# A change to a kernel

A Trainium2 kernel in raw Bass for eight cores. Each change is traced through the code before it is run; then its result is given, and at the end why.

## The inputs

From the reference program:

~~~python
D_MODEL = 1024
BATCH = 1
SEQ = 512
DEPTH = 1
GDN_HEADS = 4
GDN_DK = 64
GDN_DV = 64
GDN_CONV = 4
GDN_CHUNK = 64
MOBA_HEADS = 4
MOBA_HD = 64
MOBA_BLOCK = 256
MOBA_TOPK = 3
MOBA_QCHUNK = 32
MLA_HEADS = 4
MLA_Q_LORA = 192
MLA_KV_LORA = 128
MLA_NOPE = 64
MLA_ROPE = 32
MLA_V = 64
MLA_QBLOCK = 128
ROPE_THETA = 10000.0
S5_GROUP = 16
S5_GROUPS = 16
S5_WIDTH = S5_GROUP * S5_GROUPS
S5_STATE = 64
D_FF = 2816
FFN_CONV = 3
EPS = 1e-6
GDN_W = GDN_HEADS * GDN_DV
MOBA_W = MOBA_HEADS * MOBA_HD
MLA_W = MLA_HEADS * MLA_V
D_MIX = GDN_W + MOBA_W + MLA_W + S5_WIDTH
SPLITS = (GDN_HEADS * GDN_DK, GDN_HEADS * GDN_DK, GDN_W, GDN_W, GDN_HEADS, GDN_HEADS,
          MOBA_W, MOBA_W, MOBA_W,
          MLA_Q_LORA, MLA_KV_LORA, MLA_ROPE,
          S5_WIDTH)
N_IN = sum(SPLITS)
kernel_name = 'hymba_style_hybrid_trunk'
~~~

The reference program's inputs, by name, type and shape, before any split over the cores:

~~~text
x: float32 [1, 512, 1024]
norm1_g: float32 [1, 1024]
w_in: float32 [1, 1024, 2408]
gdn_conv_w: float32 [1, 4, 768]
gdn_a_log: float32 [1, 4]
gdn_dt_bias: float32 [1, 4]
gdn_norm_g: float32 [1, 64]
mla_q_norm_g: float32 [1, 192]
mla_w_uq: float32 [1, 192, 384]
mla_kv_norm_g: float32 [1, 128]
mla_w_ukv: float32 [1, 128, 512]
s5_lam_re: float32 [1, 16, 64]
s5_lam_im: float32 [1, 16, 64]
s5_b_re: float32 [1, 16, 64, 16]
s5_b_im: float32 [1, 16, 64, 16]
s5_c_re: float32 [1, 16, 16, 64]
s5_c_im: float32 [1, 16, 16, 64]
s5_d: float32 [1, 16, 16]
s5_log_dt: float32 [1, 16]
s5_glu_w: float32 [1, 256, 256]
s5_glu_b: float32 [1, 256]
w_out: float32 [1, 1024, 1024]
norm2_g: float32 [1, 1024]
ffn_w_up: float32 [1, 1024, 5632]
ffn_conv_w: float32 [1, 3, 5632]
ffn_w_down: float32 [1, 2816, 1024]
final_norm_g: float32 [1024]
~~~

## The kernel

This version passes the check below. Parts that the changes do not touch are left out, as marked.

~~~python
import math
from contextlib import ExitStack
import numpy as np
import concourse.bass as bass
from concourse import mybir
F32 = mybir.dt.float32
BF16 = mybir.dt.bfloat16
ALU = mybir.AluOpType
ACT = mybir.ActivationFunctionType
AX = mybir.AxisListType
CORES = 8
RING = 3
STRIP = 64
P = 128
L = 512
OWN = L // CORES
HALO = 2
WIN = OWN + HALO
W0 = L - WIN
PAD = WIN
D = 1024
KD = D // P
H = 4
HD = 64
PAIRS = H // 2
CH = 64
NCH = L // CH
QC = 2
QT = QC * CH
CONV = 4
QW = QT + CONV
LEVELS = 6
QLORA, KVLORA, ROPE, MLA_QK = 192, 128, 32, 96
G, GW, NS = 16, 16, 64
ST = G * NS // P
PROBS = 3
BLK = 4
DFF = 2816
JF = DFF // P
UPG = JF // 2
EPS = 1e-6
BIG = 1e30
ROUND = 1.5 * 2.0 ** 23
TWO_PI = (6.28125, 1.9350051879882812e-3, 3.0199159819567529e-7)
A_Q, A_K, A_V, A_Z, A_A, A_B, M_Q, M_K, M_V, C_Q, C_KV, C_KR, S_U = (
    0, 256, 512, 768, 1024, 1028, 1032, 1288, 1544, 1800, 1992, 2120, 2152)
MIX_ORDER = [6, 7, 2, 3, 4, 5, 0, 1]
EARLY = (["mvA"], ["bt"], ["lt0", "lt1"])
FILL = ["mvB", "lt2", "lt3", "uA", "uB", "z 0", "mk0", "z 1", "mk1", "su", "cq", "horner 0", "bu 0",
        "css", "zm", "bu 1", "kvss", "cqn 0", "scan 0", "mlaq", "mlak0", "mlak1", "y 0", "gelu 0",
        "mlavA", "mlavB", "glu 0", "glu 1", "score 0", "score 1", "diag 0", "score 2", "diag 1"]
LEAD = 0
PACE = (0.0, 0.114, 0.339, 0.424, 0.552, 0.625, 0.714, 0.803, 1.0)
CONSTS = [("ident", P), ("zeros", HALO), ("istack", CH), ("blockones", P), ("dmask", CH), ("level", LEVELS * CH),
# ... lines 55 to 59 left out
    _at += _w
CONST_COLS = _at
VECS = [("n1", KD), ("n2", KD), ("conv", CONV * 6), ("qn", 2), ("kvn", 1), ("glub", 2), ("sd", 2), ("gn", 1), ("lre", ST),
        ("lim", ST), ("ldt", ST), ("dtb", 1), ("alog", 1), ("taps", 3 * 2 * JF), ("b", 2 * ST * GW), ("c", 2 * ST * GW)]
VO, _at = {}, 0
for _n, _w in VECS:
    VO[_n] = _at
    _at += _w
VEC_COLS = _at
UNIT = 4 * D
IN_UNITS = 6
U_TOK, U_LATE = 2, 5
U_OUT0 = IN_UNITS
U_FFN0 = U_OUT0 + 2
DPU = 4
DOWNS = -(-JF // DPU)
FFN_ORDER = [("up", 0), ("up", 1)]
for _n in range(DOWNS):
    FFN_ORDER += [("up", _g) for _g in (2 * _n + 2, 2 * _n + 3) if _g < UPG] + [("down", _n)]
UNITS = U_FFN0 + len(FFN_ORDER)
PIECE = 1024
WARM = 3
WUQ, WUKV, WGLU = 2 * D, 3 * D, 3 * D + 512
def constants(core):
    c = np.zeros((P, CONST_COLS), np.float32)
    def put(name, a):
        c[:a.shape[0], CO[name]:CO[name] + a.shape[1]] = a
    r = np.arange(P)
# ... lines 88 to 109 left out
    put("ropec", np.tile(np.concatenate([cos, cos]), (4, 1)))
    put("ropes", np.tile(np.concatenate([-sin, sin]), (4, 1)))
# ... lines 112 to 116 left out
def vectors(a):
    v = np.zeros((P, VEC_COLS), np.float32)
    def put(name, arr, row=0, col=0):
        v[row:row + arr.shape[0], VO[name] + col:VO[name] + col + arr.shape[1]] = arr
    put("n1", a["norm1_g"][0].reshape(KD, P).T)
# ... lines 122 to 128 left out
    put("gn", np.tile(a["gdn_norm_g"][0][:, None], (2, 1)))
    put("lre", a["s5_lam_re"][0].reshape(ST, P).T)
    put("lim", a["s5_lam_im"][0].reshape(ST, P).T)
    put("ldt", np.repeat(a["s5_log_dt"][0].reshape(ST, 2).T, NS, axis=0))
    put("dtb", a["gdn_dt_bias"][0][:, None], row=64)
    put("alog", a["gdn_a_log"][0][:, None])
    put("taps", a["ffn_conv_w"][0].reshape(3 * 2 * JF, P).T)
    for r, name in enumerate(("s5_b_re", "s5_b_im")):
        b = a[name][0].reshape(ST, 2, NS, GW).transpose(1, 2, 0, 3).reshape(P, ST * GW)
# ... lines 138 to 144 left out
    def cols(at, n, width=P):
        t = np.zeros((KD, P, width), np.float32)
        t[:, :, :n] = w_in[:, at:at + n].reshape(KD, P, n)
        return t.transpose(1, 0, 2).reshape(P, KD * width)
    misc = np.zeros((KD, P, P), np.float32)
    for at, col, n in ((0, C_KR, 32), (32, C_KR + 16, 16), (48, C_KR, 16), (64, A_A, 4), (96, A_B, 4)):
        misc[:, :, at:at + n] = w_in[:, col:col + n].reshape(KD, P, n)
    misc = misc.transpose(1, 0, 2).reshape(P, D)
# ... lines 153 to 179 left out
_INS = ["x", "norm1_g", "w_in", "gdn_conv_w", "gdn_a_log", "gdn_dt_bias", "gdn_norm_g", "mla_q_norm_g",
# ... lines 181 to 183 left out
def hybrid_core(nc, a):
    ctx = ExitStack()
    with ctx:
        def sb(name, shape, dt=F32):
            return ctx.enter_context(nc.sbuf_tensor(name, shape, dt))
        def sem(name):
            return ctx.enter_context(nc.semaphore(name))
        def sems(name):
            return [sem(f"{name}{p}") for p in range(PAIRS)]
# ... lines 193 to 197 left out
        fixed = sb("fixed", [P, 3])
        n1 = sb("n1", [P, KD])
        ones = sb("ones", [P, P])
        ident16 = sb("ident16", [WIN, WIN], BF16)
        mask16 = sb("mask16", [WIN, L], BF16)
        misc = sb("misc", [P, L])
        rows = sb("rows", [P, L])
        tok = sb("tok", [P, NCH, 4, 2])
        aneg = sb("aneg", [P, 1])
# ... lines 207 to 211 left out
        GDN = 4 * 2 * L + 3 * L + 2 * 2 * QT
# ... lines 213 to 217 left out
        mov = sb("mov", [P, BLK, 256])
        utok = sb("utok", [P, BLK, 256])
        ckv = sb("ckv", [P, L])
# ... lines 221 to 228 left out
        BC = 2 * ST * 2 * GW
# ... lines 230 to 254 left out
        def frame(k, first=0, n=L):
            return hT[:, k, PAD + first:PAD + first + n]
        blocks_of, stack_of = [], []
        for p in range(PAIRS):
# ... lines 259 to 265 left out
            BLOCKED = at
# ... lines 267 to 276 left out
            stack_of.append(s)
        k0_raw = stack_of[0]["U"].rearrange("p c i -> p (c i)")
        rA, rB = (mov[0:4].rearrange("p b n -> p (b n)")[:, L * n:L * n + L] for n in range(2))
        rC, rD = (utok[0:4].rearrange("p b n -> p (b n)")[:, L * n:L * n + L] for n in range(2))
        squares = s5buf[:, 0:KD * L].rearrange("p (k t) -> p k t", k=KD)
        power = s5buf[:, 0:S5T].rearrange("p (r s t) -> p r s t", r=2, s=ST)
        tmp = s5buf[:, S5T:S5T + 4 * ST * WIN]
# ... lines 284 to 300 left out
        FFN_SLOTS = [S_S5, S_S5BUF, U_LATE % RING, S_GDN, S_GDN + 1, S_GDN + 2, S_FRAME, U_OUT0 % RING,
                     (U_OUT0 + 1) % RING]
        ps = ctx.enter_context(nc.psum_tensor("ps", [P, 8 * L], F32))
        def bank(b, n=L, at=0):
            return ps[:, b * L + at:b * L + at + n]
        both_parts = ps[:, 4 * L:8 * L].rearrange("p (h q c a i) -> p h q c a i", h=2, q=PAIRS, c=NCH // 2, a=2)
        beta_k = utok[:].rearrange("p b n -> p (b n)").rearrange("p (c a i) -> p c a i", c=NCH, a=2)
        YT = ps[0:CH, 2 * L:4 * L].rearrange("p (c n) -> p c n", c=NCH)
        WB = ps[:, 2 * L:4 * L]
        s_x = [sem(f"frame_loaded{k}") for k in range(KD)]
        s_const, s_vec, s_win, s_gain, s_store = (sem(n) for n in (
            "constants_loaded", "vectors_loaded", "window_loaded", "gain_loaded", "stored"))
# ... lines 313 to 315 left out
        side_done, side_used = ({n: sem(f"{n}_{what}") for n in ("qss", "tok")} for what in ("in_psum", "used"))
# ... lines 317 to 323 left out
        conv0, silu_done, row_act, row_dve = (sem(n) for n in (
            "conv_first_tap", "silu_done", "rows_by_scalar", "rows_by_vector"))
# ... lines 326 to 329 left out
        K_NORMED, DECAY_ARG, BETA_K, LT_DONE, KW_KD_DONE, ATT_DONE, BETA_V = range(1, 8)
        K_SUMS, GAMMA, BETA, KK, KQ, V_TOKENS = range(1, 7)
        K_SQUARES, K_FACTOR, G_LAST, G_EXP, K_HALF, K_BLOCKS, DECAY = range(1, 8)
        U_W, W_T, TRANSITIONS, W_STATE, O_PS, O_T = range(1, 7)
        U_DONE, W_DONE, WT_DONE, PT_DONE, O_SQUARES, O_FACTOR = range(1, 7)
        V_NEW, O_SUMS, O_HALF, O_NORMED, MIXED = range(1, 6)
        qd_ready, vbd_ready, m1_ps, m1_ready, x_ready, yt_ps, invT_ready, m2_ps, kv_ps, state_ready = (sems(n) for n in (
            "qd_blocks", "v_blocks", "m1_ps", "m1_ready", "inverse", "inverse_transposed", "inverse_blocks", "m2_ps",
            "state_ps", "state_ready"))
        z_ready = sem("z_silu_ready")
# ... lines 340 to 357 left out
        x3_sq, x3_sum, x3_fac, y_ready = (sem(n) for n in ("x3_squares", "x3_sums", "x3_factor", "out_ready"))
        def C(name, w=None, lo=0, hi=P, off=0):
            return const[lo:hi, CO[name] + off:CO[name] + off + (w or dict(CONSTS)[name])]
        def V(name, col=0, n=1, lo=0, hi=P):
            return vec[lo:hi, VO[name] + col:VO[name] + col + n]
        ident, istack = C("ident"), C("istack")
        S = lambda k: s5p[:, k, :]
        def blocks(t, c):
            return t[:, c].rearrange("p a i -> p (a i)")
        def flat(t):
            return t.rearrange("p c i -> p (c i)")
        def half(t, e):
            return t[HD * e:HD * e + HD]
        def ps3(b, n=NCH, at=0):
            return bank(b, n * CH, at).rearrange("p (c i) -> p c i", c=n)
        PARTS = {n: 8 for n in ("misc", "k0", "v0", "k1", "v1", "ckv", "mk0", "mk1", "mvA", "mvB", "uA", "uB")}
        PARTS.update(q=2, su=2, zm=4, cq=2)
        SUB = {"misc": (0, 0), "k0": (0, 1), "v0": (0, 2), "k1": (0, 3), "v1": (1, 0), "q": (1, 1), "ckv": (1, 3),
               "mk0": (3, 0), "mk1": (3, 1), "su": (3, 2), "zm": (4, 0), "cq": (5, 0)}
        SILU = ["k0", "v0", "q", "k1", "v1"]
        SIDE = {"qss": 2, "tok": 3}
        def done(name):
            return (side_done[name], 1) if name in SIDE else (tile_done, TN[name] + 1)
        def used(name):
            return (side_used[name], 1) if name in SIDE else (tile_used[TN[name] % 2], TN[name] // 2 + 1)
        def tile_bank(name):
            return SIDE[name] if name in SIDE else TN[name] % 2
        slot_of = [u % RING if u < U_FFN0 else FFN_SLOTS[(u - U_FFN0) % len(FFN_SLOTS)] for u in range(UNITS)]
        turn = [slot_of[:u + 1].count(slot_of[u]) for u in range(UNITS)]
        def pieces_of(u):
            if u < U_FFN0:
                return [(piece, UNIT // len(slots[slot_of[u]]) * i) for i, piece in enumerate(slots[slot_of[u]])]
            n = UNIT if u < UNITS - 1 else D * (JF - DPU * (DOWNS - 1))
            return [(weights_at(u, at, PIECE), at) for at in range(0, n, PIECE)]
        def loaded(u):
            return slot_loaded[slot_of[u]], 16 * sum(len(pieces_of(v)) for v in range(u + 1) if slot_of[v] == slot_of[u])
        def slot(u):
            return slots[slot_of[u]][0]
        def weights_at(u, at, n):
            pieces = slots[slot_of[u]]
            piece, at = divmod(at, UNIT // len(pieces))
            return pieces[piece][:, at:at + n]
        def tile(name):
            return [("proj", (name, i)) for i in range(PARTS.get(name, 1))] + [("evac", name)]
        def steps(plan):
            out = []
            for name in plan:
                out += [(name.split()[0], int(name.split()[1]))] if " " in name else tile(name)
            return out
        def chain(p):
            levels = [(s, (p, l)) for l in range(1, LEVELS) for s in ("m1", "m2")]
            return ([("gkk", p), ("gkq", p), ("gv", p), ("m1", (p, 0))] + levels + [("yt", p), ("guw", p), ("gpt", p)]
                    + [("rec", (p, c)) for c in range(NCH - 1)] + [("gws", p), ("gfin", p), ("gout", p), ("gfac", p), ("gouT", p)])
        def woven(main, fill):
            out, n = [], 0
            for m, step in enumerate(main):
                out.append(step)
                part, rest = divmod((m + 1) / len(main) * (len(PACE) - 1), 1)
                part = int(part)
                share = PACE[part] + rest * (PACE[min(part + 1, len(PACE) - 1)] - PACE[part])
                upto = round(len(fill) * share)
                out += fill[n:upto]
                n = upto
            return out
        def side_by_side(first, second):
            out = []
            for m in range(max(len(first), len(second))):
                out += first[m:m + 1] + second[m:m + 1]
            return out
        ORDER = [("rms", 0)] + tile("misc")[:8] + [("s5coef", 0), ("rmssum", 0), ("evac", "misc"), ("norm", 0)]
        ORDER += tile("k0") + tile("v0") + [("s5tab", 0)] + tile("q")
        ORDER += [("silu", "k0"), ("silu", "v0"), ("silu", "q")] + tile("k1") + tile("v1")[:8]
        ORDER += [("rows", 0), ("gnorm", 0)] + tile("qss")[:1] + tile("ckv")[:4] + [("evac", "v1"), ("rows", 1)]
        ORDER += tile("ckv")[4:8] + tile("tok") + [("gates", 0), ("evac", "qss"), ("evac", "ckv")]
        c0, c1 = chain(0), chain(1)
        ORDER += [c0[0], ("silu", "k1"), ("silu", "v1")] + steps(EARLY[0]) + [c0[1]] + steps(EARLY[1])
        ORDER += [c0[2], ("gnorm", 1)] + steps(EARLY[2]) + [c0[3], ("gates", 1)]
        fill = steps(FILL)
        for u in range(2 * H):
# ... lines 437 to 450 left out
        OUTS = [arg for step, arg in ORDER if step == "out"]
        TILES = [arg for step, arg in ORDER if step == "evac" and arg not in SIDE]
        TN = {n: i for i, n in enumerate(TILES)}
        UNIT_FREE = {0: [done("k1")], 1: [done("ckv")], 2: [done("uB")], 3: [done("su")], 4: [done("zm")],
# ... lines 455 to 459 left out
        def slot_free(u):
            if turn[u] > 1:
                return UNIT_FREE[max(v for v in range(u) if slot_of[v] == slot_of[u])]
            first = {S_FRAME: [(pv_done, 2 * H)], S_S5: [(y_ps, 1)], S_S5BUF: [(y_ps, 1)]}
            first.update({S_GDN + n: [(late_dve[p], MIXED) for p in range(PAIRS)] for n in range(3)})
            return first.get(slot_of[u], [])
        def head_of(u):
            return u // H, u % H
        SCALE = (HD ** -0.5, MLA_QK ** -0.5)
# ... lines 469 to 471 left out
        for step, arg in ORDER:
# ... lines 473 to 515 left out
        def _(pe):
            def mm(out, lhsT, rhs, start=True, stop=True):
                return pe.matmul(out, lhsT, rhs, start=start, stop=stop)
            def strips(out, lhsT, rhs, start=True, stop=True):
                for at in range(0, lhsT.shape[-1], STRIP):
                    ins = mm(out[at:at + STRIP], lhsT[:, at:at + STRIP], rhs, start, stop)
                return ins
            def weights_of(name):
                if name in ("misc", "k0", "v0"):
                    pe.wait_ge(first_loaded[SUB[name][1]], 16)
                elif name in SUB:
                    pe.wait_ge(*loaded(SUB[name][0]))
                elif name in ("mvA", "mvB", "uA", "uB"):
                    pe.wait_ge(*loaded(U_TOK))
            def project(name, i):
# ... lines 531 to 559 left out
                    pe.wait_ge(qsq, 1)
                    ins = mm(bank(b, PAIRS * QT), C("blockones"), gqs[:].rearrange("p a t -> p (a t)"))
                elif name == "tok":
                    pe.wait_ge(row_act, 6)
                    pe.wait_ge(row_dve, 3)
                    for c in range(NCH):
                        for e in range(2):
                            ins = mm(ps[64 * e:64 * e + 64, b * L + 8 * c:b * L + 8 * c + 8],
# ... lines 568 to 583 left out
                elif name == "kvss":
                    pe.wait_ge(*used("ckv"))
                    ins = mm(bank(b), ones[:], kvs[:])
                elif name == "mlaq":
# ... lines 588 to 604 left out
            def inverse_transposed(p, l, key):
                s = stack_of[p]
                pe.wait_ge(x_ready[p], l + 1)
                if wide_free[key]:
                    pe.wait_ge(*wide_free[key])
                for c in range(NCH):
                    ins = pe.transpose(YT[:, c, :], s["X"][:, c], ident)
                ins.then_inc(yt_ps[p], 1)
            def col(p, c, w=CH, at=0):
                return bank(4 + p, w, at + w * c)
            mixed = {6: (s5mix, 1), 7: (s5mix, 2), 0: (late_dve[0], MIXED), 1: (late_dve[1], MIXED)}
            mixed.update({2 + pr: (attmix, pr + 1) for pr in range(4)})
            for step, arg in ORDER:
# ... lines 618 to 622 left out
                elif step == "rmssum":
                    pe.wait_ge(sq_added, KD - 1)
                    mm(bank(7), ones[:], squares[:, 0]).then_inc(rms_ps, 1)
                elif step == "proj":
                    project(*arg)
                elif step == "gnorm":
                    p = arg
                    pe.wait_ge(s_const, 16)
                    pe.wait_ge(pre_act[p], K_SQUARES)
                    mm(bank(4 + p), C("blockones"), flat(stack_of[p]["U"])).then_inc(pre_ps[p], 1)
                elif step == "gates":
                    p = arg
                    pe.wait_ge(row_dve, 3)
                    mm(bank(6 + p), C("selbc", P, lo=0, hi=4, off=P * p), rows[0:4, :]).then_inc(pre_ps[p], 1)
                    pe.wait_ge(pre_act[p], K_FACTOR)
                    mm(bank(4 + p), C("selbc", P, lo=32, hi=36, off=P * p), rows[32:36, :]).then_inc(pre_ps[p], 1)
                elif step == "gkk":
                    p = arg
                    b, s = blocks_of[p], stack_of[p]
# ... lines 642 to 664 left out
                        ins = strips(col(p, c), blocks(blocks_of[p]["V"], c), istack)
# ... lines 666 to 853 left out
            def up_group(g, u):
                pe.wait_ge(*loaded(u))
                if g == 1:
                    pe.wait_ge(row_diag, 1)
                    mm(bank(6, WIN), ones[0:WIN], diag[:, 0]).then_inc(row_ps, 1)
                if g >= 2:
                    pe.wait_ge(up_scaled, g - 1)
                for m in range(4):
                    for k in range(KD):
                        ins = strips(bank(4 + g % 2, WIN, WIN * m), weights_at(u, L * k + P * m, P), h2T[:, k],
                                     k == 0, k == KD - 1)
                ins.then_inc(up_done, 1)
            def halves(lhsT, rhs, start, stop):
                for hf in range(2):
                    ins = mm(bank(0)[OWN * hf:OWN * hf + OWN], lhsT, rhs[hf], start, stop)
                return ins
            def down_part(n, u):
                pe.wait_ge(*loaded(u))
                if n == 0:
                    halves(C("ident", OWN, hi=WIN, off=HALO), [x2[:, L * hf:L * hf + L] for hf in range(2)], True, False)
                for j in range(DPU * n, min(DPU * n + DPU, JF)):
                    if j % 2 == 0:
                        pe.wait_ge(g_ready, j // 2 + 1)
                    ins = halves(g_all[:, j], [weights_at(u, D * (j % DPU) + L * hf, L) for hf in range(2)], False,
                                 j == JF - 1)
                ins.then_inc(down_done, 1)
# ... lines 880 to 886 left out
        def _(act):
            chain_n = [0]
            def link(ins):
                chain_n[0] += 1
                ins.then_inc(act_step, 1)
                act.wait_ge(act_step, chain_n[0])
            def use_ln_exp():
                act.preload_act_table_set("natural_log_exp_and_others")
            use_ln_exp()
            act.wait_ge(cleared, 5)
            def inverse_blocks(p):
                for e in range(2):
                    act.activation(half(blocks_of[p]["Y"], e)[:, :, e, :], YT[:, :, CH * e:CH * e + CH],
                                   ACT.Copy).then_inc(invT_ready[p], 1)
            conv_n, mask_done = 0, False
            for step, arg in ORDER:
                if step == "s5coef":
                    act.wait_ge(s_vec, 16)
                    act.activation(S(2), V("ldt", n=ST), ACT.Exp).then_inc(s5_act, 1)
                    act.wait_ge(s5_dve, 1)
                    act.activation(S(9), S(3), ACT.Exp).then_inc(s5_act, 1)
                elif step == "rms":
                    for k in range(KD):
                        act.wait_ge(s_x[k], 16)
                        act.activation(squares[:, k], frame(k), ACT.Square).then_inc(sq_ready, 1)
                elif step == "rmssum":
                    act.wait_ge(rms_ps, 1)
                    link(act.activation(rstd[:], bank(7), ACT.Ln, scale=1.0 / D, bias=fixed[:, 0:1]))
                    act.activation(rstd[:], rstd[:], ACT.Exp, scale=-0.5).then_inc(rstd_ready, 1)
                    act.wait_ge(s_const, 16)
                    act.activation(ident16[:], C("ident", WIN, hi=WIN), ACT.Copy).then_inc(masks16, 1)
                    act.activation(mask16[:], C("mask", hi=WIN), ACT.Copy).then_inc(masks16, 1)
                elif step == "s5tab":
                    act.wait_ge(rms_ps, 1)
                    for s in range(ST):
                        ins = act.activation(power[:, 1, s], C("steps"), ACT.Exp, scale=s5p[:, 3, s:s + 1])
                    ins.then_inc(mag_ready, 1)
                    act.wait_ge(s5_dve, 2)
                    act.activation(S(7), S(6), ACT.Sin).then_inc(s5_act, 1)
                    act.activation(S(8), S(16), ACT.Sin).then_inc(s5_act, 1)
                elif step == "evac":
                    name = arg
                    b = tile_bank(name)
# ... lines 930 to 934 left out
                    if name == "k0":
                        act.wait_ge(*used(name))
                        act.activation(gk[0], k0_raw, ACT.Copy, scale=V("conv", 6 * 3 + 2)).then_inc(conv0, 1)
                    elif name in ("v0", "k1", "v1"):
                        p, j = int(name[1]), "qkv".index(name[0])
                        act.activation((gk if j == 1 else gv)[p], bank(b), ACT.Copy,
                                       scale=V("conv", 6 * 3 + 2 * j + p)).then_inc(conv0, 1)
                    elif name == "q":
                        for p in range(PAIRS):
                            act.activation(gq[:, p], bank(b, QT, QW * p + CONV), ACT.Copy,
                                           scale=V("conv", 6 * 3 + p)).then_inc(conv0, 1)
                    elif name == "qss":
                        act.wait_ge(*done(name))
                        link(act.activation(gqs[:].rearrange("p a t -> p (a t)"), bank(b, PAIRS * QT), ACT.Ln,
                                            bias=fixed[:, 0:1]))
                        act.activation(gqs[:].rearrange("p a t -> p (a t)"), gqs[:].rearrange("p a t -> p (a t)"), ACT.Exp,
                                       scale=-0.5, bias=fixed[:, 1:2]).then_inc(free, 1)
                    elif name == "bt":
                        act.activation(bt.rearrange("p r f n -> p (r f n)"), bank(b), ACT.Copy).then_inc(free, 1)
                    elif name[:2] == "lt":
                        r, s0 = divmod(4 * int(name[2]), ST)
                        act.activation(power[:, r, s0:s0 + 4].rearrange("p s n -> p (s n)"), bank(b), ACT.Copy).then_inc(free, 1)
                    elif name in ("mvA", "mvB"):
                        if name == "mvA":
                            act.wait_ge(row_dve, 3)
                        m = 2 * (name == "mvB")
                        act.activation(mov[:, m:m + 2].rearrange("p m n -> p (m n)"), bank(b), ACT.Copy).then_inc(free, 1)
                    elif name in ("uA", "uB"):
                        act.wait_ge(pre_ps[PAIRS - 1], KK)
# ... lines 964 to 982 left out
                    elif name == "css":
                        act.activation(cqs[:, 0], bank(b, WIN), ACT.Ln, scale=1.0 / QLORA, bias=fixed[:, 0:1]).then_inc(free, 1)
                        act.wait_ge(*used(name))
                        act.activation(cqs[:, 0], cqs[:, 0], ACT.Exp, scale=-0.5).then_inc(cq_fac, 1)
                    elif name == "kvss":
                        act.activation(kvs[:], bank(b), ACT.Ln, scale=1.0 / KVLORA, bias=fixed[:, 0:1]).then_inc(free, 1)
                        act.wait_ge(*used(name))
                        act.activation(kvs[:], kvs[:], ACT.Exp, scale=-0.5).then_inc(kv_fac, 1)
                    elif name == "mlaq":
                        for h in range(H):
# ... lines 993 to 1014 left out
                        act.activation(gqs[:].rearrange("p a t -> p (a t)"), t, ACT.Square).then_inc(qsq, 1)
                elif step == "rows" and arg == 0:
                    act.wait_ge(*used("misc"))
                    act.activation(rA, misc[64:68, :], ACT.Identity, bias=V("dtb", lo=64, hi=68)).then_inc(row_act, 1)
                    act.activation(rC, misc[96:100, :], ACT.Tanh, scale=0.5).then_inc(row_act, 1)
                    act.wait_ge(row_act, 1)
                    link(act.activation(rB, rA, ACT.Abs))
                    use_ln_exp()
                    act.activation(aneg[0:4], V("alog", hi=4), ACT.Exp).then_inc(row_act, 1)
                    link(act.activation(rB, rB, ACT.Exp, scale=-1.0))
                    act.activation(rB, rB, ACT.Ln, bias=fixed[0:4, 2:3]).then_inc(row_act, 1)
                elif step == "rows":
                    act.wait_ge(row_dve, 2)
                    act.activation(rB, rows[0:4, :], ACT.Exp).then_inc(row_act, 1)
                    act.activation(rows[96:100, :], rD, ACT.Exp).then_inc(row_act, 1)
                elif step == "gnorm":
                    p = arg
                    t = flat(stack_of[p]["U"])
                    if p:
                        use_ln_exp()
                    act.wait_ge(silu_done, SILU.index(f"k{p}") + 1)
                    act.activation(t, gk[p], ACT.Square).then_inc(pre_act[p], 1)
                    act.wait_ge(pre_ps[p], K_SUMS)
                    link(act.activation(t, bank(4 + p), ACT.Ln, bias=fixed[:, 0:1]))
                    act.activation(t, t, ACT.Exp, scale=-0.5).then_inc(pre_act[p], 1)
                elif step == "gates":
                    p = arg
                    b, s = blocks_of[p], stack_of[p]
                    act.wait_ge(pre_ps[p], GAMMA)
                    act.activation(glast[p][:], ps3(6 + p)[:, :, CH - 1], ACT.Exp).then_inc(pre_act[p], 1)
                    act.activation(expg[p][:], bank(6 + p, QT, L - QT), ACT.Exp).then_inc(pre_act[p], 1)
                    act.wait_ge(pre_dve[p], K_NORMED)
                    act.wait_ge(blocks_clear, 2)
# ... lines 1048 to 1050 left out
                    act.wait_ge(pre_dve[p], DECAY_ARG)
                    act.activation(flat(s["DT"]), flat(s["DT"]), ACT.Exp).then_inc(pre_act[p], 1)
                elif step in ("m1", "yt"):
                    p, l = (arg, LEVELS) if step == "yt" else arg
# ... lines 1055 to 1057 left out
                elif step == "guw":
                    p = arg
                    act.wait_ge(late_ps[p], U_W)
                    act.activation(flat(stack_of[p]["U"]), bank(4 + p), ACT.Copy).then_inc(late_act[p], 1)
                    act.activation(blocks_of[p]["W"].rearrange("p c a i -> p (c a i)"), WB, ACT.Copy,
                                   scale=-1.0).then_inc(late_act[p], 1)
# ... lines 1064 to 1127 left out
            def tile_of(g, m):
                return m // 2 * JF + 2 * g + m % 2
# ... lines 1130 to 1135 left out
                                   scale=V("taps", 2 * 2 * JF + tile_of(g, m))).then_inc(up_tap, 1)
# ... lines 1137 to 1145 left out
        def _(dve):
            chain_n = [0]
            def link(ins):
                chain_n[0] += 1
                ins.then_inc(dve_step, 1)
                dve.wait_ge(dve_step, chain_n[0])
            def taps(dst, b, at, col, name):
                for tap, back in ((2, 1), (1, 2), (0, 3)):
                    n = dst.shape[1]
                    skip = max(0, back - at)
                    src = k0_raw[:, 0:n - skip] if name == "k0" else bank(b, n - skip, at + skip - back)
                    ins = dve.scalar_tensor_tensor(dst[:, skip:], src,
                                                   V("conv", 6 * tap + col), dst[:, skip:], ALU.mult, ALU.add)
                    if back < 3:
                        link(ins)
                return ins
            def tokc(q, p, e=None):
                v = tok[:] if e is None else tok[64 * e:64 * e + 64]
                return v[:, :, q, p:p + 1].broadcast_to([P if e is None else 64, NCH, CH])
            conv_n = 0
            for step, arg in ORDER:
                if step == "s5coef":
                    dve.wait_ge(s_vec, 16)
                    dve.tensor_scalar(S(0), V("lre", n=ST), -1e-4, None, ALU.min)
                    link(dve.tensor_copy(S(1), V("lim", n=ST)))
# ... lines 1171 to 1180 left out
                    link(dve.scalar_tensor_tensor(S(16), S(6), -1.0, S(6), ALU.mult, ALU.max))
                    dve.tensor_scalar(S(16), S(16), -1.0, math.pi / 2, ALU.mult, ALU.add).then_inc(s5_dve, 1)
                    link(dve.tensor_tensor(S(12), S(0), S(0), ALU.mult))
                    link(dve.tensor_tensor(S(13), S(1), S(1), ALU.mult))
                    link(dve.tensor_tensor(S(12), S(12), S(13), ALU.add))
                    link(dve.reciprocal(S(13), S(12)))
                elif step == "rms":
                    dve.wait_ge(s_n1, 16)
                    for k in range(KD):
                        dve.wait_ge(sq_ready, k + 1)
                        dve.tensor_scalar(frame(k), frame(k), n1[:, k:k + 1], None, ALU.mult).then_inc(gained, 1)
                        if k > 1:
                            dve.wait_ge(sq_added, k - 1)
                        if k:
                            dve.tensor_tensor(squares[:, 0], squares[:, 0], squares[:, k], ALU.add).then_inc(sq_added, 1)
                elif step == "norm":
                    for k in range(KD):
                        if k < KD - 1:
                            dve.wait_ge(raw_used, k + 1)
                        else:
                            dve.wait_ge(*done("k0"))
                        dve.tensor_tensor(frame(k), frame(k), rstd[:], ALU.mult).then_inc(h_ready, 1)
                elif step == "s5tab":
                    dve.wait_ge(s5_act, 4)
                    link(dve.tensor_tensor(S(10), S(9), S(8), ALU.mult))
                    link(dve.tensor_tensor(S(11), S(9), S(7), ALU.mult))
# ... lines 1207 to 1223 left out
                    link(dve.tensor_tensor(bbar[:, 1], bbar[:, 1], bbar[:, 2], ALU.add))
                    dve.wait_ge(s_const, 16)
                    for r in range(2):
                        for g in range(2):
                            ins = dve.tensor_scalar(bbd[:, r, :, g, :], bbar[:, r], C("bmask", 1, off=g), None, ALU.mult)
                    ins.then_inc(bbd_ready, 1)
                elif step == "evac":
# ... lines 1231 to 1244 left out
                    elif name in ("v0", "k1", "v1"):
                        p, j = int(name[1]), "qkv".index(name[0])
                        conv_n += 1
                        dve.wait_ge(conv0, conv_n)
                        taps((gk if j == 1 else gv)[p], b, 0, 2 * j + p, name).then_inc(free, 1)
                    elif name == "q":
                        conv_n += PAIRS
# ... lines 1252 to 1258 left out
                    elif name == "tok":
                        dve.wait_ge(*done(name))
                        dve.tensor_copy(tok[:].rearrange("p c q r -> p (c q r)"), bank(b, 8 * NCH)).then_inc(free, 1)
                    elif name == "mlaq":
                        dve.wait_ge(q_copied, H)
# ... lines 1264 to 1270 left out
                        dve.tensor_tensor(ropet[0:32, 0], misc[0:32], C("ropec", hi=32), ALU.mult)
                        link(dve.tensor_tensor(ropet[0:32, 1], misc[32:64], C("ropes", lo=32, hi=64), ALU.mult))
                        dve.tensor_tensor(k96[HD:MLA_QK, 0], ropet[0:32, 0], ropet[0:32, 1], ALU.add).then_inc(krot, 1)
                elif step == "rows" and arg == 0:
                    dve.wait_ge(row_act, 4)
                    dve.wait_ge(cleared, 5)
                    link(dve.scalar_tensor_tensor(rA, rA, 0.0, rB, ALU.max, ALU.add))
                    link(dve.tensor_scalar(rA, rA, aneg[0:4], -1.0, ALU.mult, ALU.mult))
                    dve.tensor_tensor_scan(rows[0:4, :], C("scanmask", hi=4), rA, 0.0, ALU.mult, ALU.add).then_inc(row_dve, 1)
                    link(dve.tensor_scalar(rC, rC, 0.5, 0.5, ALU.mult, ALU.add))
                    dve.tensor_copy(rows[32:36, :], rC)
                    dve.wait_ge(row_dve, 1)
                    gam = rows[0:4, :].rearrange("p (c i) -> p c i", c=NCH)
                    dve.tensor_tensor(rD.rearrange("p (c i) -> p c i", c=NCH),
                                      gam[:, :, CH - 1:CH].broadcast_to([4, NCH, CH]), gam, ALU.subtract).then_inc(row_dve, 1)
                elif step == "rows":
                    dve.wait_ge(row_act, 5)
                    dve.tensor_tensor(rows[64:68, :], rC, rB, ALU.mult).then_inc(row_dve, 1)
                elif step == "gates":
                    p = arg
                    s = stack_of[p]
                    dve.wait_ge(pre_act[p], K_FACTOR)
                    dve.tensor_tensor(gk[p], gk[p], flat(s["U"]), ALU.mult).then_inc(pre_dve[p], 1)
                    dve.wait_ge(*used("tok"))
                    dve.wait_ge(pre_ps[p], GAMMA)
                    dve.wait_ge(pre_act[p], G_EXP)
                    link(dve.tensor_tensor(s["DT"], ps3(6 + p), tokc(0, p), ALU.subtract))
                    dve.scalar_tensor_tensor(s["DT"], s["DT"], 0.0, C("dmask").unsqueeze(1).broadcast_to([P, NCH, CH]),
                                             ALU.min, ALU.add).then_inc(pre_dve[p], 1)
                    dve.wait_ge(pre_dve[p], K_NORMED)
                    dve.wait_ge(pre_ps[p], BETA)
                    if p == 0:
                        dve.wait_ge(row_act, 6)
                        dve.wait_ge(row_dve, 3)
                    dve.tensor_tensor(beta_k[:, :, 0], gk[p].rearrange("p (c i) -> p c i", c=NCH), ps3(4 + p),
                                      ALU.mult).then_inc(pre_dve[p], 1)
                elif step == "gkk":
# ... lines 1308 to 1332 left out
                    dve.tensor_tensor(stack_of[p]["U"], ps3(4 + p), tokc(1, p), ALU.mult).then_inc(pre_dve[p], 1)
# ... lines 1334 to 1478 left out
        def _(pool):
            chain_n = [0]
            def link(ins):
                chain_n[0] += 1
                ins.then_inc(pool_step, 1)
                pool.wait_ge(pool_step, chain_n[0])
            def copy(out, src):
                return pool.tensor_scalar(out, src, 1.0, 0.0, ALU.mult, ALU.add)
# ... lines 1487 to 1501 left out
            for step, arg in ORDER:
# ... lines 1503 to 1527 left out
                elif step == "gates":
                    p = arg
                    if p == 0:
                        pool.wait_ge(s_const, 16)
                        pool.wait_ge(row_act, 6)
                        pool.wait_ge(row_dve, 3)
                        copy(beta_k[:, :, 1], istack.unsqueeze(1).broadcast_to([P, NCH, CH])).then_inc(identity_set, 1)
                    pool.wait_ge(pre_act[p], G_EXP)
                    pool.wait_ge(q_ready, 1)
# ... lines 1537 to 1597 left out
def kernel(**inputs):
# ... lines 1599 to 1610 left out
    aps = {n: nc.dram_tensor(n, arr.shape, F32, kind="ExternalInput").ap() for n, arr in maps[0].items()}
    aps["out"] = nc.dram_tensor("out", (OWN, D), F32, kind="ExternalOutput").ap()
# ... lines 1613 to 1616 left out
~~~

## The check

Each version is built for the chip and then run in the instruction-level simulator with its race detector on. The run must end, and the outputs must be finite and agree with the reference within bounds. A version can fail by a data race, a semaphore race, a deadlock, NaN or inf, wrong values, a read of memory that it has not written, or a refusal by the build. The simulator fills memory that was never written with NaN and refuses most reads of bytes that still belong to an earlier tile. The race detector takes semaphore waits and drains, with what follows from them, as order. Queue order serves between TensorE's matmuls and transposes, except in the row-tile case below; on another engine it does not order a compute instruction's write after an earlier compute instruction's read, whatever the distance. It also counts as data races, when nothing orders them, two engines on one PSUM bank and 32-partition quadrant, reads included; two matmuls from different row tiles of one tiling mode into one bank and quadrant; and two Pool instructions in which different Q7 cores both read or both write the same 16 partitions, the cores being counted from each operand's start partition. A wait on an engine's compute instruction covers its earlier compute instructions. Most reads of SBUF or PSUM bytes last written under another tensor's name are refused, padding included.

## Change 1, to the kernel above

~~~diff
--- before.py
+++ after.py
@@ -60,7 +60,7 @@
     _at += _w
 CONST_COLS = _at
 VECS = [("n1", KD), ("n2", KD), ("conv", CONV * 6), ("qn", 2), ("kvn", 1), ("glub", 2), ("sd", 2), ("gn", 1), ("lre", ST),
-        ("lim", ST), ("ldt", ST), ("dtb", 1), ("alog", 1), ("taps", 3 * 2 * JF), ("b", 2 * ST * GW), ("c", 2 * ST * GW)]
+        ("lim", ST), ("ldt", ST), ("dtb", 1), ("alog", 1), ("sign", 1), ("taps", 3 * 2 * JF), ("b", 2 * ST * GW), ("c", 2 * ST * GW)]
 VO, _at = {}, 0
 for _n, _w in VECS:
     VO[_n] = _at
@@ -131,7 +131,9 @@
     put("lim", a["s5_lam_im"][0].reshape(ST, P).T)
     put("ldt", np.repeat(a["s5_log_dt"][0].reshape(ST, 2).T, NS, axis=0))
     put("dtb", a["gdn_dt_bias"][0][:, None], row=64)
-    put("alog", a["gdn_a_log"][0][:, None])
+    put("alog", a["gdn_a_log"][0][:, None], row=64)
+    put("sign", np.ones((H, 1), np.float32), row=64)
+    put("sign", -np.ones((H, 1), np.float32), row=96)
     put("taps", a["ffn_conv_w"][0].reshape(3 * 2 * JF, P).T)
     for r, name in enumerate(("s5_b_re", "s5_b_im")):
         b = a[name][0].reshape(ST, 2, NS, GW).transpose(1, 2, 0, 3).reshape(P, ST * GW)
@@ -277,6 +279,7 @@
             stack_of.append(s)
         k0_raw = stack_of[0]["U"].rearrange("p c i -> p (c i)")
         rA, rB = (mov[0:4].rearrange("p b n -> p (b n)")[:, L * n:L * n + L] for n in range(2))
+        gate_arg, gate_log = (mov[0:100].rearrange("p b n -> p (b n)")[64:100, L * n:L * n + L] for n in range(2))
         rC, rD = (utok[0:4].rearrange("p b n -> p (b n)")[:, L * n:L * n + L] for n in range(2))
         squares = s5buf[:, 0:KD * L].rearrange("p (k t) -> p k t", k=KD)
         power = s5buf[:, 0:S5T].rearrange("p (r s t) -> p r s t", r=2, s=ST)
@@ -333,6 +336,7 @@
         U_W, W_T, TRANSITIONS, W_STATE, O_PS, O_T = range(1, 7)
         U_DONE, W_DONE, WT_DONE, PT_DONE, O_SQUARES, O_FACTOR = range(1, 7)
         V_NEW, O_SUMS, O_HALF, O_NORMED, MIXED = range(1, 6)
+        GATE_LOGS, GAMMAS, LAST_LESS_GAMMA, BETA_DECAY = range(1, 5)
         qd_ready, vbd_ready, m1_ps, m1_ready, x_ready, yt_ps, invT_ready, m2_ps, kv_ps, state_ready = (sems(n) for n in (
             "qd_blocks", "v_blocks", "m1_ps", "m1_ready", "inverse", "inverse_transposed", "inverse_blocks", "m2_ps",
             "state_ps", "state_ready"))
@@ -424,13 +428,13 @@
             for m in range(max(len(first), len(second))):
                 out += first[m:m + 1] + second[m:m + 1]
             return out
-        ORDER = [("rms", 0)] + tile("misc")[:8] + [("s5coef", 0), ("rmssum", 0), ("evac", "misc"), ("norm", 0)]
-        ORDER += tile("k0") + tile("v0") + [("s5tab", 0)] + tile("q")
-        ORDER += [("silu", "k0"), ("silu", "v0"), ("silu", "q")] + tile("k1") + tile("v1")[:8]
-        ORDER += [("rows", 0), ("gnorm", 0)] + tile("qss")[:1] + tile("ckv")[:4] + [("evac", "v1"), ("rows", 1)]
-        ORDER += tile("ckv")[4:8] + tile("tok") + [("gates", 0), ("evac", "qss"), ("evac", "ckv")]
+        ORDER = [("rms", 0)] + tile("misc")[:8] + [("s5coef", 0), ("rmssum", 0), ("evac", "misc"), ("norm", 0), ("rows", 0)]
+        ORDER += tile("k0") + [("rows", 1)] + tile("v0") + [("rows", 2), ("s5tab", 0)] + tile("q")
+        ORDER += [("rows", 3), ("silu", "k0"), ("silu", "v0"), ("silu", "q")] + tile("k1") + tile("tok") + [("s5bar", 0)]
+        ORDER += tile("v1")[:4] + [("gnorm", 0)] + tile("v1")[4:6] + tile("qss")[:1] + tile("v1")[6:]
+        ORDER += [("gates", 0), ("evac", "qss"), ("s5mag", 0)] + tile("ckv")[:6]
         c0, c1 = chain(0), chain(1)
-        ORDER += [c0[0], ("silu", "k1"), ("silu", "v1")] + steps(EARLY[0]) + [c0[1]] + steps(EARLY[1])
+        ORDER += [c0[0]] + tile("ckv")[6:] + [("silu", "k1"), ("silu", "v1")] + steps(EARLY[0]) + [c0[1]] + steps(EARLY[1])
         ORDER += [c0[2], ("gnorm", 1)] + steps(EARLY[2]) + [c0[3], ("gates", 1)]
         fill = steps(FILL)
         for u in range(2 * H):
@@ -560,8 +564,8 @@
                     pe.wait_ge(qsq, 1)
                     ins = mm(bank(b, PAIRS * QT), C("blockones"), gqs[:].rearrange("p a t -> p (a t)"))
                 elif name == "tok":
-                    pe.wait_ge(row_act, 6)
-                    pe.wait_ge(row_dve, 3)
+                    pe.wait_ge(row_act, 3)
+                    pe.wait_ge(row_dve, BETA_DECAY)
                     for c in range(NCH):
                         for e in range(2):
                             ins = mm(ps[64 * e:64 * e + 64, b * L + 8 * c:b * L + 8 * c + 8],
@@ -632,9 +636,10 @@
                     mm(bank(4 + p), C("blockones"), flat(stack_of[p]["U"])).then_inc(pre_ps[p], 1)
                 elif step == "gates":
                     p = arg
-                    pe.wait_ge(row_dve, 3)
+                    pe.wait_ge(row_dve, BETA_DECAY)
                     mm(bank(6 + p), C("selbc", P, lo=0, hi=4, off=P * p), rows[0:4, :]).then_inc(pre_ps[p], 1)
                     pe.wait_ge(pre_act[p], K_FACTOR)
+                    pe.wait_ge(row_act, 3)
                     mm(bank(4 + p), C("selbc", P, lo=32, hi=36, off=P * p), rows[32:36, :]).then_inc(pre_ps[p], 1)
                 elif step == "gkk":
                     p = arg
@@ -917,13 +922,14 @@
                     act.activation(ident16[:], C("ident", WIN, hi=WIN), ACT.Copy).then_inc(masks16, 1)
                     act.activation(mask16[:], C("mask", hi=WIN), ACT.Copy).then_inc(masks16, 1)
                 elif step == "s5tab":
+                    act.wait_ge(s5_dve, 2)
+                    act.activation(S(7), S(6), ACT.Sin).then_inc(s5_act, 1)
+                    act.activation(S(8), S(16), ACT.Sin).then_inc(s5_act, 1)
+                elif step == "s5mag":
                     act.wait_ge(rms_ps, 1)
                     for s in range(ST):
                         ins = act.activation(power[:, 1, s], C("steps"), ACT.Exp, scale=s5p[:, 3, s:s + 1])
                     ins.then_inc(mag_ready, 1)
-                    act.wait_ge(s5_dve, 2)
-                    act.activation(S(7), S(6), ACT.Sin).then_inc(s5_act, 1)
-                    act.activation(S(8), S(16), ACT.Sin).then_inc(s5_act, 1)
                 elif step == "evac":
                     name = arg
                     b = tile_bank(name)
@@ -956,7 +962,7 @@
                         act.activation(power[:, r, s0:s0 + 4].rearrange("p s n -> p (s n)"), bank(b), ACT.Copy).then_inc(free, 1)
                     elif name in ("mvA", "mvB"):
                         if name == "mvA":
-                            act.wait_ge(row_dve, 3)
+                            act.wait_ge(row_dve, BETA_DECAY)
                         m = 2 * (name == "mvB")
                         act.activation(mov[:, m:m + 2].rearrange("p m n -> p (m n)"), bank(b), ACT.Copy).then_inc(free, 1)
                     elif name in ("uA", "uB"):
@@ -1015,18 +1021,24 @@
                         act.activation(gqs[:].rearrange("p a t -> p (a t)"), t, ACT.Square).then_inc(qsq, 1)
                 elif step == "rows" and arg == 0:
                     act.wait_ge(*used("misc"))
-                    act.activation(rA, misc[64:68, :], ACT.Identity, bias=V("dtb", lo=64, hi=68)).then_inc(row_act, 1)
-                    act.activation(rC, misc[96:100, :], ACT.Tanh, scale=0.5).then_inc(row_act, 1)
-                    act.wait_ge(row_act, 1)
-                    link(act.activation(rB, rA, ACT.Abs))
-                    use_ln_exp()
-                    act.activation(aneg[0:4], V("alog", hi=4), ACT.Exp).then_inc(row_act, 1)
-                    link(act.activation(rB, rB, ACT.Exp, scale=-1.0))
-                    act.activation(rB, rB, ACT.Ln, bias=fixed[0:4, 2:3]).then_inc(row_act, 1)
-                elif step == "rows":
-                    act.wait_ge(row_dve, 2)
+                    act.wait_ge(s_vec, 16)
+                    act.activation(aneg[64:68], V("alog", lo=64, hi=68), ACT.Exp)
+                    link(act.activation(gate_arg, misc[64:100, :], ACT.Identity, bias=V("dtb", lo=64, hi=100),
+                                        scale=V("sign", lo=64, hi=100)))
+                    link(act.activation(gate_log, gate_arg, ACT.Abs))
+                    link(act.activation(gate_log, gate_log, ACT.Exp, scale=-1.0))
+                    act.activation(gate_log, gate_log, ACT.Ln, bias=fixed[64:100, 2:3]).then_inc(row_act, 1)
+                elif step == "rows" and arg == 2:
+                    act.wait_ge(row_dve, GATE_LOGS)
+                    act.activation(rC, gate_arg[32:36], ACT.Exp, scale=-1.0)
+                    act.activation(rows[32:36, :], gate_arg[32:36], ACT.Exp, scale=-1.0)
+                    act.wait_ge(row_dve, LAST_LESS_GAMMA)
                     act.activation(rB, rows[0:4, :], ACT.Exp).then_inc(row_act, 1)
                     act.activation(rows[96:100, :], rD, ACT.Exp).then_inc(row_act, 1)
+                elif step == "gnorm":
+                    p = arg
+                    t = flat(stack_of[p]["U"])
+                    use_ln_exp()
                 elif step == "gnorm":
                     p = arg
                     t = flat(stack_of[p]["U"])
@@ -1200,7 +1212,7 @@
                         else:
                             dve.wait_ge(*done("k0"))
                         dve.tensor_tensor(frame(k), frame(k), rstd[:], ALU.mult).then_inc(h_ready, 1)
-                elif step == "s5tab":
+                elif step == "s5bar":
                     dve.wait_ge(s5_act, 4)
                     link(dve.tensor_tensor(S(10), S(9), S(8), ALU.mult))
                     link(dve.tensor_tensor(S(11), S(9), S(7), ALU.mult))
@@ -1271,20 +1283,20 @@
                         dve.tensor_tensor(ropet[0:32, 0], misc[0:32], C("ropec", hi=32), ALU.mult)
                         link(dve.tensor_tensor(ropet[0:32, 1], misc[32:64], C("ropes", lo=32, hi=64), ALU.mult))
                         dve.tensor_tensor(k96[HD:MLA_QK, 0], ropet[0:32, 0], ropet[0:32, 1], ALU.add).then_inc(krot, 1)
-                elif step == "rows" and arg == 0:
-                    dve.wait_ge(row_act, 4)
+                elif step == "rows" and arg == 1:
+                    dve.wait_ge(row_act, 1)
                     dve.wait_ge(cleared, 5)
-                    link(dve.scalar_tensor_tensor(rA, rA, 0.0, rB, ALU.max, ALU.add))
-                    link(dve.tensor_scalar(rA, rA, aneg[0:4], -1.0, ALU.mult, ALU.mult))
+                    dve.scalar_tensor_tensor(gate_arg, gate_arg, 0.0, gate_log, ALU.max, ALU.add).then_inc(row_dve, 1)
+                    dve.wait_ge(row_dve, GATE_LOGS)
+                    link(dve.tensor_scalar(rA, gate_arg[0:4], aneg[64:68], -1.0, ALU.mult, ALU.mult))
+                    dve.wait_ge(s_const, 16)
                     dve.tensor_tensor_scan(rows[0:4, :], C("scanmask", hi=4), rA, 0.0, ALU.mult, ALU.add).then_inc(row_dve, 1)
-                    link(dve.tensor_scalar(rC, rC, 0.5, 0.5, ALU.mult, ALU.add))
-                    dve.tensor_copy(rows[32:36, :], rC)
-                    dve.wait_ge(row_dve, 1)
+                    dve.wait_ge(row_dve, GAMMAS)
                     gam = rows[0:4, :].rearrange("p (c i) -> p c i", c=NCH)
                     dve.tensor_tensor(rD.rearrange("p (c i) -> p c i", c=NCH),
                                       gam[:, :, CH - 1:CH].broadcast_to([4, NCH, CH]), gam, ALU.subtract).then_inc(row_dve, 1)
-                elif step == "rows":
-                    dve.wait_ge(row_act, 5)
+                elif step == "rows" and arg == 3:
+                    dve.wait_ge(row_act, 2)
                     dve.tensor_tensor(rows[64:68, :], rC, rB, ALU.mult).then_inc(row_dve, 1)
                 elif step == "gates":
                     p = arg
@@ -1300,8 +1312,8 @@
                     dve.wait_ge(pre_dve[p], K_NORMED)
                     dve.wait_ge(pre_ps[p], BETA)
                     if p == 0:
-                        dve.wait_ge(row_act, 6)
-                        dve.wait_ge(row_dve, 3)
+                        dve.wait_ge(row_act, 3)
+                        dve.wait_ge(row_dve, BETA_DECAY)
                     dve.tensor_tensor(beta_k[:, :, 0], gk[p].rearrange("p (c i) -> p c i", c=NCH), ps3(4 + p),
                                       ALU.mult).then_inc(pre_dve[p], 1)
                 elif step == "gkk":
@@ -1529,8 +1541,8 @@
                     p = arg
                     if p == 0:
                         pool.wait_ge(s_const, 16)
-                        pool.wait_ge(row_act, 6)
-                        pool.wait_ge(row_dve, 3)
+                        pool.wait_ge(row_act, 3)
+                        pool.wait_ge(row_dve, BETA_DECAY)
                         copy(beta_k[:, :, 1], istack.unsqueeze(1).broadcast_to([P, NCH, CH])).then_inc(identity_set, 1)
                     pool.wait_ge(pre_act[p], G_EXP)
                     pool.wait_ge(q_ready, 1)
~~~

### Trace

1. The hunks, in order.
- `VECS`: one new column `sign`; later offsets in `vec` shift by one.
- `vectors`: `alog` moves to rows 64..67; `sign` is +1 on rows 64..67 and -1 on rows 96..99.
- Views: `gate_arg`, `gate_log` on partitions 64..99 of `mov`, columns 0..511 and 512..1023.
- Names: `GATE_LOGS, GAMMAS, LAST_LESS_GAMMA, BETA_DECAY` = 1, 2, 3, 4 for `row_dve`.
- `ORDER`: `rows` split into 0..3, `tok` before `v1`, new steps `s5bar` and `s5mag`, `ckv` later.
- TensorE `tok` and `gates`: waits on `row_act` 3 and `row_dve` 4.
- ScalarE `s5tab`/`s5mag`: the Exp loop into `power` moves, the Sins stay.
- ScalarE `mvA`: waits `row_dve` 4.
- ScalarE `rows` rewritten; an extra `elif step == "gnorm"` branch is inserted before the existing one.
- VectorE: `s5tab` renamed `s5bar`; `rows` 1 and 3 rewritten; the `gates` waits change. Pool: the `gates` waits change.

2. Operands of the new views. `mov[0:100]` rearranged and cut `[64:100, ...]` gives 36 partitions from 64 by 512 columns. `gate_arg[0:4]` is partitions 64..67 and `gate_arg[32:36]` is 96..99. The VectorE `scalar_tensor_tensor(gate_arg, gate_arg, 0.0, gate_log, ...)` has two SBUF inputs, both starting at 64, so the quadrant hazard does not arise. `tensor_scalar(rA, gate_arg[0:4], aneg[64:68], ...)` has its input and pointer scalar both at 64, with output at 0. All are fp32 in SBUF. Scale and bias as [36,1] pointers are what the Trainium skill's ScalarE page allows. Legal as far as printed.

3. Are partitions 68..95 of `misc` written before `misc[64:100, :]` reads them? The evacuation of `misc` is in the omitted lines. The weights for those columns are zeros in the printed `misc` array, so a whole-bank copy would give zeros. The printed lines do not settle it. The bias and sign there come from `np.zeros`, thus are finite.

4. Arithmetic. Rows 64..67: x + dtb, then max(x,0) + ln(1 + exp(-|x|)), a softplus, times `aneg` and -1, as before. Rows 96..99: argument -b, softplus(-b), then Exp with scale -1.0 gives sigmoid(b), equal to the old 0.5·tanh(b/2) + 0.5. The values hold.

5. Counts on `row_act`: rows 0 makes 1 (Ln), rows 2 makes 2 (`rB`) and 3 (`rows[96:100]`). On `row_dve`: `gate_arg` 1, scan 2, `rD` 3, `rows[64:68]` 4. VectorE rows 1 waits `row_act` 1, ScalarE rows 2 waits `row_dve` 1 then 3, VectorE rows 3 waits `row_act` 2. Each wait has a producer earlier in `ORDER` on the other engine, so there is no cycle here. The unsignalled writes of `rC` and `rows[32:36]` precede the increment to 2, and a wait on an engine's compute instruction covers its earlier compute instructions. `aneg[64:68]` is covered by VectorE's wait on `row_act` 1, whose increment is on the later Ln.

6. Does the `mvA` evacuation overwrite `mov` while something still reads it? `act.wait_ge(row_dve, BETA_DECAY)` follows VectorE's rows 3, which followed `row_act` 2. That covers ScalarE's own reads of `gate_arg[32:36]` and VectorE's reads of `rA` and `rB`. Closed.

7. TensorE at `tok`, now before `v1`: it waits `row_act` 3 and `row_dve` 4, both produced by steps before `tok` on every queue. `TILES` without side tiles stays misc, k0, v0, q, k1, v1, ckv, so `TN` and the tile semaphores keep their values. `s5bar` waits `s5_act` 4: two from `s5coef`, two Sins from `s5tab`, which precedes it. Pool's use of `mag_ready` lies in omitted lines and is left open.

8. The `gnorm` branch on ScalarE. The chain after the change reads:
`elif step == "gnorm":` / `p = arg` / `t = flat(stack_of[p]["U"])` / `use_ln_exp()`
and then again
`elif step == "gnorm":` with `act.wait_ge(silu_done, ...)`, `act.activation(t, gk[p], ACT.Square).then_inc(pre_act[p], 1)`, the wait on `K_SUMS`, the Ln and the Exp with its increment.
In an if/elif chain only the first true branch runs. Is the second branch reachable by another step name? Its condition is the same string and the first carries no condition on `arg`, so no. For p = 0 and p = 1 ScalarE emits only a table preload; the Square, Ln and Exp are never emitted.

9. Who else could raise `pre_act[0]` to 1? The names are `K_SQUARES, K_FACTOR, G_LAST, G_EXP, K_HALF, K_BLOCKS, DECAY` = 1..7. The first two belonged to the lost branch. The next printed increment is in ScalarE's `gates`, behind `act.wait_ge(pre_ps[p], GAMMA)`, i.e. `pre_ps[0]` >= 2.

10. TensorE by hand. After `tok` and `tile("v1")[:4]` it takes `("gnorm", 0)`: `pe.wait_ge(pre_act[p], K_SQUARES)`, with `pre_act[0]` = 0. Behind it on the same queue are `v1` parts 4..7, `qss`, and `gates`, whose first matmul makes `pre_ps[0]`. ScalarE passes its preload and next needs either the finished `v1` (its evacuation precedes `gates`) or `pre_ps[0]` >= 2. Both come only from TensorE instructions behind the stuck wait. VectorE likewise stops at `v1`'s `conv0` count or at `pre_act[0]` >= `K_FACTOR`. Nothing breaks the cycle.

11. Could anything fail before this? Up to TensorE's `gnorm` the executed new work is rows 0..3, `tok` and the S5 steps. The row buffers are ordered (steps 5 and 6). `power` shares `s5buf` with `squares`, and `s5mag`, which waits `rms_ps`, sits after the stuck place in `ORDER`; ScalarE does not get there. The open items are the unseen evacuation of `misc` from step 3 and Pool's use of `mag_ready` from step 7.

12. Weighing. The shadowed branch removes the only producers of `pre_act` 1 and 2 while TensorE, VectorE and Pool still wait on that semaphore; that holds on every schedule. An unwritten part of `misc` is only possible. The forecast is that TensorE waits for ever at the first `gnorm`, and the run ends in a deadlock.

Verdict before the run: it deadlocks (chance of passing: 2 in 100).

### Result

The version deadlocked.

~~~text
DeadlockException: Deadlock detected!
simulate(): machine quiescent with 43 timeline(s) still parked — deadlock:
  core 0 I-2494: parked on SemWait { wait: SyncWait { sync_type: semaphore, id: 125, ant_name: Some("tile_in_psum"), wait_mode: sem_ge_imm, wait_value: Some(6), wait_reg: None }, receive_overhead_ns: 8 }
  core 0 I-297: parked on SemWait { wait: SyncWait { sync_type: semaphore, id: 157, ant_name: Some("operands_by_scalar0"), wait_mode: sem_ge_imm, wait_value: Some(1), wait_reg: None }, receive_overhead_ns: 29 }
  core 0 I-2991: parked on SemWait { wait: SyncWait { sync_type: semaphore, id: 149, ant_name: Some("conv_first_tap"), wait_mode: sem_ge_imm, wait_value: Some(6), wait_reg: None }, receive_overhead_ns: 7 }
[cut]
~~~

## Trying a fix

Steps 8 to 10 found this fault. The wait on "operands_by_scalar0" for 1 is likely TensorE's `K_SQUARES` wait; "conv_first_tap" for 6 is VectorE at `v1`, and "tile_in_psum" for 6 is `v1` unfinished. One `gnorm` branch must supply both preload and activations.

~~~diff
--- before.py
+++ after.py
@@ -1040,9 +1040,4 @@
                     t = flat(stack_of[p]["U"])
                     use_ln_exp()
-                elif step == "gnorm":
-                    p = arg
-                    t = flat(stack_of[p]["U"])
-                    if p:
-                        use_ln_exp()
                     act.wait_ge(silu_done, SILU.index(f"k{p}") + 1)
                     act.activation(t, gk[p], ACT.Square).then_inc(pre_act[p], 1)
~~~

The merged branch preloads the table for both pairs, then emits Square, Ln and Exp, so `pre_act` reaches 1 and 2 and TensorE passes `gnorm`. The later counts up to `DECAY` fit again. What remains is what the deadlock hid: the moved `s5mag` may meet a left-out wait. The printed counts agree, so a pass is likelier. Chance of passing: 84 in 100.

The patched version passed the check.

The run confirms that emitting the `gnorm` increments again ends the deadlock, and that no second fault hid behind it in the simulator; the patched version was not run on a chip. The patch cures the fault and gives up no overlap and no part of the change. Deleting the inserted branch and making the later preload unconditional gives the same branch, so it is not a different fix. Tying `operands_by_scalar0` to `pre_act[0]` was a guess at a left-out line.

## Why change 1 failed

Python runs only the first true branch of an `if`/`elif` chain, so a later branch with the same condition emits nothing. The rule comes from the language and needs no left-out line. Before the change ScalarE's chain had a single `gnorm` branch, which held the conditional preload together with the increments. A chip would hang too: the Trainium skill's page on debugging hangs names an unsatisfiable set of semaphore waits as a usual cause of kernel hangs.

The trace in hindsight. Steps 8 to 10 decided it, and they hold.

Step 3 and the `mag_ready` remark in step 7 rested on left-out lines. The patched version keeps the read of `misc[64:100, :]` and the steps `s5mag` and `s5bar`, and it passes. In the simulator those bytes are therefore written and that order is accepted; neither was a second fault there.

To carry over. When a change inserts or moves a branch in an `if`/`elif` chain over step names, look for an earlier condition that is true for the same steps, identical or wider, and confirm that every increment in the shadowed branch that any engine waits on still has a producer.
